# Two-layer transformer with sparse and forgetting attention and squared-ReLU MLP

A Trainium2 kernel in Tile, and a series of changes to it. Each change is traced through the code, then its result is given.

The kernel runs two layers over 256 tokens, kept as two 128-row tiles `X[t]`. `Weights` streams weight units by DMA into `raw` slots and splits all but the raw-kind ones into float32r `whi` and `wlo` tiles on Activation and DVE ahead of use; `mm3` forms each product from three matmuls accumulated in PSUM. Projections, scores, softmax and the output projection are interleaved by generators, and `sandwich` applies post-norm, residual and the transposed input of the next stage in up to three steps. Work is ordered by data dependencies and by slot rings per tag, in which a tile takes its slot at its first write. Inside the `manual_schedule` regions the named engines also keep code order.

## The kernel

This version passes the check below.

~~~python
from contextlib import ExitStack
import numpy as np
import concourse.bass as bass
import concourse.tile as tile
from concourse import mybir
F32 = mybir.dt.float32
F32R = mybir.dt.float32r
AF = mybir.ActivationFunctionType
OP = mybir.AluOpType
PSUM = bass.MemoryType.PSUM
P = 128
D = 1024
S = 256
NT = 2
DEPTH = 2
HD = 64
FF = 4096
NIN = 2848
NEG = -1e30
PRIO = 400
EPS = 1e-6
SEGS = ((0, 128, 0), (128, 384, 1))
GELU_C = 1.5957691216057308
C_ID, C_ROPE, C_SID, C_TRI, C_MASK, C_CM, C_M01, C_ROW, C_SEL, C_END = np.cumsum(
    [0, 128, 64, 32, 256, 256, 32, 32, 8, 8]).tolist()
def constants():
    c = np.zeros((P, C_END), np.float32)
    i = np.arange(P)
    c[:, C_ID:C_ID + P] = np.eye(P)
    causal = np.where(i[None, :] <= i[:, None], 0.0, NEG)
    c[:, C_MASK + 128:C_MASK + 256] = causal
    c[:, C_TRI:C_TRI + 128] = i[:, None] <= i[None, :]
    c[:, C_TRI + 128:C_TRI + 256] = 1.0
    inv = np.float32(500000.0) ** (-np.arange(8, dtype=np.float32) * np.float32(2.0) / np.float32(16.0))
    for t in range(NT):
        ang = (i + t * P).astype(np.float32)[:, None] * inv[None, :].astype(np.float32)
        o = C_ROPE + 32 * t
        c[:, o:o + 8] = c[:, o + 8:o + 16] = np.cos(ang)
        c[:, o + 16:o + 24] = -np.sin(ang)
        c[:, o + 24:o + 32] = np.sin(ang)
        ok = (16 * np.arange(16) + 31)[None, :] <= (i + t * P)[:, None]
        c[:, C_CM + 16 * t:C_CM + 16 * t + 16] = np.where(ok, 0.0, NEG)
        c[:, C_M01 + 16 * t:C_M01 + 16 * t + 16] = ok
    for h in range(8):
        c[16 * h:16 * h + 16, C_ROW + h] = 1.0
        c[h, C_SEL + h] = c[64 + h, C_SEL + h] = 1.0
    for m in range(32):
        c[m::32, C_SID + m] = 1.0
    return c
class Weights:
    LOADS, SPLITS = 7, 2
    def __init__(self, nc, pool, units):
        self.nc, self.pool, self.units = nc, pool, units
        self.raw, self.done = {}, {}
        self.loaded = self.cut = 0
    def load(self, upto):
        while self.loaded <= min(upto, len(self.units) - 1):
            i = self.loaded
            self.loaded += 1
            kind, shape, src = self.units[i]
            raw = self.pool.tile([P] + shape, F32, name="wraw", tag="raw", bufs=self.LOADS - self.SPLITS)
            self.nc.sync.dma_start(raw, src)
            self.raw[i] = raw
    def split(self, upto):
        while self.cut <= min(upto, len(self.units) - 1):
            i = self.cut
            self.cut += 1
            kind, shape, src = self.units[i]
            raw = self.raw.pop(i)
            if kind == "raw":
                self.done[i] = raw
                continue
            hi = self.pool.tile([P] + shape, F32R, name="whi", tag="whi", bufs=6)
            lo = self.pool.tile([P] + shape, F32R, name="wlo", tag="wlo", bufs=6)
            self.nc.scalar.activation(hi, raw, AF.Copy)
            self.nc.vector.tensor_sub(lo, raw, hi.bitcast(F32))
            self.done[i] = (hi, lo)
    def get(self, i):
        self.load(i + self.SPLITS)
        self.split(i + self.SPLITS)
        self.load(i + self.LOADS)
        return self.done.pop(i)
def body(tc, A, consts_in, out):
    with ExitStack() as ctx:
        sb = ctx.enter_context(tc.tile_pool(name="sb", bufs=1))
        wp = ctx.enter_context(tc.tile_pool(name="wp", bufs=1))
        pp = ctx.enter_context(tc.tile_pool(name="pp", bufs=1, space=PSUM))
        trunk(tc, A, consts_in, out, sb, wp, pp)
def trunk(tc, A, consts_in, out, sb, wp, pp):
    nc = tc.nc
    def psum(tag):
        return pp.tile([P, 512], F32, name=tag, tag=tag, bufs={"acc": 4, "s": 3, "o": 1}[tag])
    def small(shape, name, bufs=2):
        return sb.tile(shape, F32, name=name, tag=name, bufs=bufs)
    units, index = [], {}
    def add_unit(key, shape, src, kind="split"):
        index[key] = len(units)
        units.append((kind, shape, src))
    PARTS = [(0, 2), (2, 4), (4, 6), (6, 8)]
    FIRST = [(0, 1), (1, 2), (2, 4), (4, 6), (6, 8)]
    parts_of = lambda l, c: FIRST if (l, c) == (0, 0) else PARTS
    CHUNKS = [(512, 1024), (1024, 1312), (0, 512), (1312, 1824), (1824, 2336), (2336, 2848)]
    RIDES = {}
    seq = [(1, 2), (1, 3), (2, 0), (2, 1), (2, 2), (2, 3), (3, 0), (3, 1)]
    for j, cq in enumerate(seq):
        RIDES[cq] = ("kv"[j // 4], j % 4)
    for l in range(DEPTH):
        w_in = A["w_in"][l].rearrange("(k p) n -> p k n", p=P)
        for c, (a, b) in enumerate(CHUNKS):
            for q, (k0, k1) in enumerate(parts_of(l, c)):
                add_unit((l, "in", c, q), [k1 - k0, b - a], w_in[:, k0:k1, a:b])
                if (c, q) in RIDES:
                    s, j = RIDES[c, q]
                    w1 = A["cmp_w1_" + s][l].rearrange("(k p) n -> p k n", p=P)
                    add_unit((l, "w1" + s, j), [4, 256], w1[:, 4 * j:4 * j + 4, :], "raw")
        wo = A["w_out"][l].rearrange("(k p) n -> p k n", p=P)
        for k in range(8):
            add_unit((l, "out", k), [1, D], wo[:, k:k + 1, :])
        wu = A["w_up"][l].rearrange("(k p) n -> p k n", p=P)
        wd = A["w_down"][l].rearrange("(k p) n -> p k n", p=P)
        def up_units(fc):
            for q in range(4):
                add_unit((l, "up", fc, q), [2, 512],
                         wu[:, 2 * q:2 * q + 2, fc * 512:fc * 512 + 512])
        up_units(0)
        for fc in range(8):
            if fc < 7:
                up_units(fc + 1)
            for q in range(4):
                add_unit((l, "dn", fc, q), [1, D], wd[:, 4 * fc + q:4 * fc + q + 1, :])
    W = Weights(nc, wp, units)
    def weight(*key):
        return W.get(index[key])
    nc.scalar.preload_act_table_set("natural_log_exp_and_others")
    X = [sb.tile([P, D], F32, name=f"x{t}") for t in range(NT)]
    cst = sb.tile([P, C_END], F32, name="cst")
    ident = cst[:, C_ID:C_ID + P]
    xin = A["x"][0].rearrange("(t p) d -> t p d", p=P)
    grow = sb.tile([P, D], F32, name="grow", tag="gain", bufs=2)[0:1, :]
    nc.sync.dma_start(grow, A["g_pre_mix"][0:1, :])
    nc.sync.dma_start(cst[:, :P], consts_in[:, :P])
    for n in range(2):
        nc.sync.dma_start(X[0][:, n * 512:n * 512 + 512], xin[0][:, n * 512:n * 512 + 512])
    W.load(1)
    nc.sync.dma_start(X[1], xin[1])
    W.load(3)
    nc.sync.dma_start(cst[:, P:C_TRI], consts_in[:, P:C_TRI])
    W.load(4)
    eps_t = small([P, 1], "eps", 1)
    nc.vector.memset(eps_t, EPS)
    one_t = small([P, 1], "one", 1)
    nc.vector.memset(one_t, 1.0)
    ones_row = small([1, P], "ones_row", 1)
    nc.vector.memset(ones_row, 1.0)
    kst = {}
    kbd = sb.tile([P, 2, 2, 16], F32, name="kbd")
    nc.vector.memset(kbd, 0.0)
    for s in "kv":
        kst[s] = sb.tile([P, 16, 2, 16], F32, name="kst" + s)
        nc.vector.memset(kst[s][:, 8:, :, 15:16], 0.0)
    lf = [sb.tile([P, 72], F32, name=f"lf{t}") for t in range(NT)]
    for t in range(NT):
        nc.vector.memset(lf[t], 0.0)
    def load_gain(name, l):
        g = sb.tile([P, D], F32, name=name, tag="gain", bufs=2)
        nc.sync.dma_start(g, A[name][l].partition_broadcast(P))
        return g
    def load_params(l):
        rows = small([37, P], "rows", 1)
        nc.sync.dma_start(rows, A["rows"][l])
        bias = small([P, 96], "bias")
        nc.sync.dma_start(bias, A["bias"][l].partition_broadcast(P))
        w2t = small([P, 2, 2, 2, HD], "w2", 1)
        nc.sync.dma_start(w2t, A["w2"][l])
        return rows, bias, {"k": w2t[:, 0], "v": w2t[:, 1]}
    tokt = lambda name: sb.tile([P, 512], F32, name=name, tag="tok", bufs=4)
    def mm3(ps, a, b, start, stop, check=True):
        for j, (u, v) in enumerate(((0, 0), (0, 1), (1, 0))):
            nc.tensor.matmul(ps, a[u], b[v], start=start and j == 0, stop=stop and j == 2,
                             skip_group_check=not check)
    def split(src, dst):
        nc.scalar.activation(dst[0], src, AF.Copy)
        nc.vector.tensor_sub(dst[1], src, dst[0].bitcast(F32))
    def rsqrt_into(v, tag):
        y = small([P, 1], tag + "y", 4)
        nc.scalar.activation(y, v, AF.Ln, bias=eps_t)
        nc.scalar.activation(y, y, AF.Exp, scale=-0.5)
        t = small([P, 1], tag + "t", 4)
        nc.vector.tensor_scalar(t, v, EPS, -0.5, op0=OP.add, op1=OP.mult)
        nc.vector.scalar_tensor_tensor(t, y, t, y, op0=OP.mult, op1=OP.mult)
        r = small([P, 1], tag + "r", 4)
        nc.vector.scalar_tensor_tensor(r, t, 1.5, y, op0=OP.add, op1=OP.mult)
        return r
    def rstd_of_x(t, tag):
        junk = small([P, 512], "rl").bitcast(mybir.dt.bfloat16)
        ssq = small([P, 1], tag + "s")
        nc.scalar.activation(junk, X[t], AF.Square, scale=1.0 / 32.0, accum_out=ssq)
        return rsqrt_into(ssq, tag)
    def new_xT():
        return [sb.tile([P, 8, S], F32R, name=f"xT{j}", tag=f"xT{j}", bufs=1) for j in range(2)]
    half = lambda n: slice(n * 512, n * 512 + 512)
    def to_xT(t, n, xg, xT):
        ps = psum("s")
        for k in range(4):
            nc.tensor.transpose(ps[:, k * P:k * P + P], xg[:, k * P:k * P + P], ident)
        split(ps.rearrange("p (k n) -> p k n", k=4), [y[:, 4 * n:4 * n + 4, t * P:t * P + P] for y in xT])
    def pre_gain(g_post, g_next):
        xo = []
        for t in range(NT):
            xo.append(sb.tile([P, D], F32, name="xo", tag="xo", bufs=2))
            nc.vector.tensor_mul(xo[t], X[t], g_next)
        nc.vector.tensor_mul(g_next, g_next, g_post)
        return g_next, xo
    def sandwich(t, acc, g_post, pre=None, xT=None, r4=None, r2=None, store=None):
        sq = small([P, 2], "sq")
        m = small([P, D], "pm", 1)
        mg = small([P, D], "pmg", 1) if pre else None
        for n in range(2):
            junk = small([P, 512], "rl")
            nc.scalar.activation(junk, acc[n], AF.Square, scale=1.0 / 32.0, accum_out=sq[:, n:n + 1])
            if pre:
                nc.vector.tensor_mul(mg[:, half(n)], acc[n], pre[0][:, half(n)])
            else:
                nc.vector.tensor_mul(m[:, half(n)], acc[n], g_post[:, half(n)])
        v = small([P, 1], "ss")
        if r4 is None:
            nc.vector.tensor_add(v, sq[:, 0:1], sq[:, 1:2])
        else:
            nc.vector.tensor_scalar(v, sq[:, 0:1], sq[:, 1:2], r4, op0=OP.add, op1=OP.mult)
        r = rsqrt_into(v, "pn")
        if r2 is not None:
            rr = small([P, 1], "pnrr", 4)
            nc.vector.tensor_mul(rr, r, r2)
            r = rr
        if pre:
            xg = []
            for n in range(2):
                xg.append(tokt("xg"))
                for c in (0, 256):
                    a = n * 512 + c
                    nc.vector.scalar_tensor_tensor(xg[n][:, c:c + 256], mg[:, a:a + 256], r, pre[1][t][:, a:a + 256],
                                                   op0=OP.mult, op1=OP.add)
            yield
            for n in range(2):
                to_xT(t, n, xg[n], xT)
            yield
            for n in range(2):
                nc.vector.tensor_mul(m[:, half(n)], acc[n], g_post[:, half(n)])
        for n in range(2):
            nc.vector.scalar_tensor_tensor(X[t][:, half(n)], m[:, half(n)], r, X[t][:, half(n)],
                                           op0=OP.mult, op1=OP.add)
            if store is not None:
                nc.sync.dma_start(store[:, half(n)], X[t][:, half(n)])
        yield
    def rope(dst, src, t, nh):
        o = C_ROPE + 32 * t
        cc = cst[:, None, o:o + 16].to_broadcast([P, nh, 16])
        ns = cst[:, None, o + 16:o + 24].to_broadcast([P, nh, 8])
        sn = cst[:, None, o + 24:o + 32].to_broadcast([P, nh, 8])
        t1 = small([P, 8, 16], "rope1")[:, :nh, :]
        t2 = small([P, 8, 16], "rope2")[:, :nh, :]
        nc.vector.tensor_mul(t1[:, :, 0:8], src[:, :, 8:16], ns)
        nc.vector.tensor_mul(t1[:, :, 8:16], src[:, :, 0:8], sn)
        nc.vector.tensor_mul(t2, src[:, :, 0:16], cc)
        nc.vector.tensor_add(dst[:, :, 0:16], t2, t1)
    qT_tile = lambda name: sb.tile([P, 4, S], F32, name=name, tag="qT", bufs=3)
    heads = lambda x: x.rearrange("p (h d) -> p h d", d=HD)
    gps = [psum("acc") for n in range(2)]
    for n in range(2):
        nc.tensor.matmul(gps[n], ones_row, grow[:, half(n)], start=True, stop=True)
    xT = new_xT()
    for n in range(2):
        xg = tokt("xg")
        nc.vector.tensor_mul(xg, X[0][:, half(n)], gps[n])
        to_xT(0, n, xg, xT)
    selr = sb.tile([P, 8], F32R, name="selr")
    r_mix = [None, None]
    carry = None
    for l in range(DEPTH):
        first = l == 0
        if first:
            params = load_params(0)
            nc.sync.dma_start(cst[:, C_TRI:], consts_in[:, C_TRI:])
        rows, bias, w2 = params
        smT = small([P, 37], "smT", 1)
        posT = {"k": smT[:, 0:16], "v": smT[:, 16:32]}
        b1T = smT[:, 32:36]
        b2k = smT[:, 36:37]
        kv_tok, kS, kW, q_tok, q_rot = ([None] * 2 for _ in range(5))
        vS, vW, fV, gate = ([None] * 2 for _ in range(4))
        T = {}
        oT = {}
        accs = {}
        def dup(dst, src, r):
            nc.scalar.activation(dst.rearrange("p (h j d) -> p h j d", j=2, d=HD),
                                 heads(src)[:, :, None, :].to_broadcast([P, src.shape[1] // HD, 2, HD]),
                                 AF.Copy, scale=r)
        def evac0(t, ps):
            r = r_mix[t]
            kv_tok[t] = tokt("kv_tok")
            dup(kv_tok[t], ps[:, 0:256], r)
            kS[t] = small([P, 256], "kS")
            dup(kS[t], ps[:, 256:384], r)
            vS[t] = small([P, 128], "vS")
            nc.vector.tensor_scalar(vS[t], ps[:, 384:512], r, None, op0=OP.mult)
            rope(heads(kS[t]), heads(kS[t]), t, 4)
        def evac1(t, ps):
            r = r_mix[t]
            kW[t] = small([P, 256], "kW")
            dup(kW[t], ps[:, 0:128], r)
            z = small([P, 32], "z")
            nc.vector.scalar_tensor_tensor(z, ps[:, 256:288], r, bias[:, 0:32], op0=OP.mult, op1=OP.add)
            vW[t] = small([P, 128], "vW")
            nc.vector.tensor_scalar(vW[t], ps[:, 128:256], r, None, op0=OP.mult)
            zf = z[:, 24:32]
            a = small([P, 8], "absz")
            nc.vector.scalar_tensor_tensor(a, zf, -1.0, zf, op0=OP.mult, op1=OP.max)
            gate[t] = small([P, 24], "gate")
            nc.scalar.activation(gate[t], z[:, 0:24], AF.Exp, scale=-1.0)
            nc.scalar.activation(a, a, AF.Exp, scale=-1.0)
            nc.scalar.activation(a, a, AF.Ln, bias=one_t)
            m = small([P, 8], "minz")
            nc.vector.tensor_scalar(m, zf, 0.0, -8.0, op0=OP.min, op1=OP.mult)
            rope(heads(kW[t]), heads(kW[t]), t, 4)
            nc.vector.tensor_scalar(gate[t], gate[t], 1.0, None, op0=OP.add)
            nc.vector.reciprocal(gate[t], gate[t])
            for o in (0, 64):
                nc.vector.scalar_tensor_tensor(lf[t][:, o:o + 8], a, 8.0, m, op0=OP.mult, op1=OP.add)
        def evac2(t, ps):
            q_tok[t], q_rot[t] = tokt("q_tok"), tokt("q_rot")
            nc.scalar.activation(q_tok[t], ps, AF.Copy, scale=r_mix[t])
            nc.vector.tensor_scalar(q_rot[t], ps, r_mix[t], None, op0=OP.mult)
            rope(heads(q_rot[t]), heads(q_tok[t]), t, 8)
        def evac_tok(name):
            def f(t, ps):
                if name == "fV":
                    fV[t] = sb.tile([P, 512], F32, name="fV", tag="fV", bufs=2)
                    nc.scalar.activation(fV[t], ps, AF.Copy, scale=r_mix[t])
                else:
                    T[name, t] = tokt(name)
                    if t:
                        nc.scalar.activation(T[name, t], ps, AF.Copy, scale=r_mix[t])
                    else:
                        nc.vector.tensor_scalar(T[name, t], ps, r_mix[t], None, op0=OP.mult)
            return f
        def transpose_into(dst, src, t, eng):
            ps = psum("s")
            for j in range(4):
                nc.tensor.transpose(ps[:, j * P:j * P + P], src[:, j * P:j * P + P], ident)
            o = dst[:, :, t * P:t * P + P]
            i = ps.rearrange("p (j n) -> p j n", j=4)
            if eng:
                nc.scalar.activation(o, i, AF.Copy)
            else:
                nc.vector.tensor_copy(o, i)
        def k_transpose(src):
            ps = psum("s")
            for g in range(2):
                for t in range(NT):
                    nc.tensor.transpose(ps[:, g * S + t * P:g * S + t * P + P], src[t][:, g * P:g * P + P], ident)
            kT = small([P, 2, S], "kT")
            nc.scalar.activation(kT, ps.rearrange("p (g n) -> p g n", g=2), AF.Copy)
            return kT
        def gather_blocks(si):
            s = "kv"[si]
            ps = psum("s")
            for g in range(2):
                for t in range(NT):
                    nc.tensor.transpose(ps[:, g * S + t * P:g * S + t * P + P],
                                        kv_tok[t][:, (2 * si + g) * P:(2 * si + g) * P + P], ident)
            for g in range(2):
                src = ps[:, g * S:g * S + S].rearrange("p (c i j) -> p i c j", c=16, j=2)
                for j in range(2):
                    h = slice(j * HD, j * HD + HD)
                    nc.vector.tensor_add(kst[s][h, 0:8, g, :], src[h, :, :, j],
                                         posT[s][h, 0:8, None].to_broadcast([HD, 8, 16]))
                    nc.vector.tensor_add(kst[s][h, 8:16, g, 0:15], src[h, :, 1:16, j],
                                         posT[s][h, 8:16, None].to_broadcast([HD, 8, 15]))
        def hidden_part(s, q):
            if q == 0:
                T["hid"] = psum("o")
            w1 = weight(l, "w1" + s, q)
            for c in range(4):
                i = 4 * q + c
                nc.tensor.matmul(T["hid"][32 * c:32 * c + 32, :256],
                                 kst[s][:, i, :, :].rearrange("p g n -> p (g n)"), w1[:, c, :],
                                 start=q == 0, stop=q == 3, tile_position=(0, 32 * c))
            if q == 3:
                T["hs" + s] = small([P, 256], "hs")
                nc.vector.tensor_copy(T["hs" + s], T["hid"][:, :256])
        def hidden_T(s):
            si = "kv".index(s)
            pT = psum("s")
            for c in range(2):
                nc.tensor.matmul(pT[:, c * 32:c * 32 + 32], T["hs" + s][:, c * P:c * P + P],
                                 cst[:, C_SID:C_SID + 32], start=True, stop=True)
            u = small([P, 2, 32], "gu")
            nc.vector.tensor_add(u, pT[:, :64].rearrange("p (c n) -> p c n", c=2),
                                 b1T[:, 2 * si:2 * si + 2, None].to_broadcast([P, 2, 32]))
            z = small([P, 2, 32], "gz")
            nc.vector.tensor_mul(z, u, u)
            nc.vector.tensor_scalar(z, z, 0.044715, 1.0, op0=OP.mult, op1=OP.add)
            nc.vector.tensor_mul(z, z, u)
            nc.scalar.activation(z, z, AF.Exp, scale=-GELU_C)
            T["gu" + s], T["gz" + s] = u, z
        def hidden_gelu(s):
            u, z = T["gu" + s], T["gz" + s]
            nc.vector.tensor_scalar(z, z, 1.0, None, op0=OP.add)
            nc.vector.reciprocal(z, z)
            h = small([P, 2, 32], "gh")
            nc.vector.tensor_mul(h, u, z)
            T["gh" + s] = h
            if s == "v":
                hv = small([P, 2, 2, 4, 16], "hv", 1)
                for c in range(2):
                    nc.vector.tensor_copy(hv[:, c], h[:, c].rearrange("p (g n) -> p g n", g=2)[
                        :, :, None, :].to_broadcast([P, 2, 4, 16]))
                T["hv"] = hv
        def compressed_k():
            ps = psum("s")
            for c in range(2):
                nc.tensor.matmul(ps[:, 0:32], w2["k"][:, c].rearrange("p j d -> p (j d)"), T["ghk"][:, c, :],
                                 start=c == 0, stop=c == 1)
            for j in range(2):
                hh = slice(j * HD, j * HD + HD)
                nc.vector.tensor_scalar(kbd[hh, :, j, :], ps[hh, 0:32].rearrange("p (g n) -> p g n", g=2),
                                        b2k[hh], None, op0=OP.add)
        def compressed_v():
            ps = psum("s")
            for c in range(2):
                nc.tensor.matmul(ps[:, 0:128], T["hv"][:, c].rearrange("p g r n -> p (g r n)"),
                                 w2["v"][:, c].rearrange("p j d -> p (j d)"), start=c == 0, stop=c == 1)
            vf = small([P, 2, HD], "vf", 1)
            nc.vector.tensor_add(vf, ps[:, 0:128].rearrange("p (j d) -> p j d", j=2),
                                 bias[:, None, 32:96].to_broadcast([P, 2, HD]))
            vbig = small([P, 4, 2, HD], "vbig", 1)
            for p in range(4):
                nc.vector.tensor_mul(vbig[:, p], vf, cst[:, C_ROW + 2 * p:C_ROW + 2 * p + 2, None].to_broadcast(
                    [P, 2, HD]))
            T["vbig"] = vbig
        b8 = lambda x: x.to_broadcast([P, 8, 16])
        def compressed_scores(t):
            ps = psum("s")
            for p in range(4):
                nc.tensor.matmul(ps[:, p * 32:p * 32 + 32], T["qT"][:, p, t * P:t * P + P],
                                 kbd[:, p // 2].rearrange("p j n -> p (j n)"), start=True, stop=True)
            s = small([P, 8, 16], "cs")
            nc.vector.tensor_add(s, ps[:, :128].rearrange("p (h n) -> p h n", h=8),
                                 b8(cst[:, None, C_CM + 16 * t:C_CM + 16 * t + 16]))
            mx = small([P, 8], "cmx")
            nc.vector.tensor_reduce(mx, s, axis=mybir.AxisListType.X, op=OP.max)
            nc.vector.tensor_sub(s, s, b8(mx[:, :, None]))
            nc.scalar.activation(s, s, AF.Exp, scale=0.125)
            T["cs", t] = s
        def compressed_scale(t):
            s = T["cs", t]
            sm = small([P, 8], "csm")
            nc.vector.tensor_reduce(sm, s, axis=mybir.AxisListType.X, op=OP.add)
            nc.vector.reciprocal(sm, sm)
            nc.vector.tensor_mul(sm, sm, gate[t].rearrange("p (h b) -> p h b", b=3)[:, :, 0])
            nc.vector.tensor_mul(s, s, b8(cst[:, None, C_M01 + 16 * t:C_M01 + 16 * t + 16]))
            nc.vector.tensor_mul(s, s, b8(sm[:, :, None]))
        def compressed_T():
            ps2 = psum("s")
            for t in range(NT):
                nc.tensor.transpose(ps2[:, t * P:t * P + P], T["cs", t].rearrange("p h n -> p (h n)"), ident)
            T["pcT"] = small([P, S], "pcT", 1)
            nc.scalar.activation(T["pcT"], ps2[:, :S], AF.Copy)
        def forget_sums():
            ps = psum("s")
            nc.tensor.matmul(ps[:72, :S], lf[0], cst[:, C_TRI:C_TRI + S], start=True, stop=False)
            nc.tensor.matmul(ps[:72, P:S], lf[1], cst[:, C_TRI:C_TRI + P], start=False, stop=True)
            cum = sb.tile([72, S], F32R, name="cum", tag="cum", bufs=1)
            nc.scalar.activation(cum, ps[:72, :S], AF.Copy)
            nc.vector.tensor_sub(cum[64:72], ps[64:72, :S], cum[64:72].bitcast(F32))
            T["cum"] = cum
        def in_chunk(c, evac, by_token=False):
            n = CHUNKS[c][1] - CHUNKS[c][0]
            parts = parts_of(l, c)
            ps = [None, None]
            ws = {}
            def piece(t, k, hi, lo, k0):
                if k == 0:
                    ps[t] = psum("acc")
                mm3(ps[t][:, :n], [y[:, k, t * P:t * P + P] for y in xT], (hi[:, k - k0, :], lo[:, k - k0, :]),
                    k == 0, k == 7)
            if by_token:
                for t in range(NT):
                    for q, (k0, k1) in enumerate(parts):
                        if t == 0:
                            ws[q] = weight(l, "in", c, q)
                        for k in range(k0, k1):
                            piece(t, k, *ws[q], k0)
                            yield
                    evac(t, ps[t])
                    yield
                return
            for q, (k0, k1) in enumerate(parts):
                w = weight(l, "in", c, q)
                for k in range(k0, k1):
                    for t in range(NT):
                        piece(t, k, *w, k0)
                        yield
                if (c, q) in RIDES:
                    hidden_part(*RIDES[c, q])
                    yield
            for t in range(NT):
                evac(t, ps[t])
            yield
        def out_k(k, ts=(0, 1), w=None):
            hi, lo = w or weight(l, "out", k)
            kind = "nsa" if k < 4 else "fox"
            for t in ts:
                for n in range(2):
                    if k == 0:
                        accs[t, n] = psum("acc")
                    mm3(accs[t, n], [oT[kind, j][:, k % 4, t * P:t * P + P] for j in range(2)],
                        (hi[:, 0, half(n)], lo[:, 0, half(n)]), k == 0, k == 7)
                    yield
        done = set()
        def stream():
            def part(name, gen):
                yield from gen
                done.add(name)
            yield from part("c1", in_chunk(1, evac1))
            yield from part("c2", in_chunk(2, evac2))
            yield from part("c3", in_chunk(3, evac_tok("fq")))
            yield from part("c4", in_chunk(4, evac_tok("fk")))
            yield from part("c5", in_chunk(5, evac_tok("fV")))
            for k in range(5):
                while ("o", k) not in done:
                    yield "wait"
                yield from part(("out", k), out_k(k))
        st_gen = stream()
        def fill(n):
            for _ in range(n):
                if next(st_gen, "end") in ("wait", "end"):
                    return
        def fill_to(name):
            while name not in done:
                assert next(st_gen, "end") not in ("wait", "end")
        def scores(e):
            kind, pair, par, (qT, kT, g, br, V, cols) = e[:4]
            h = slice(par * HD, par * HD + HD)
            ps = psum("s")
            for o, n, q0 in ((0, 128, 0), (128, 256, 128)):
                d = ps[:, o:o + n]
                nc.tensor.matmul(d, T[qT][h, pair, q0:q0 + P], T[kT][h, g, 0:n], start=True, stop=kind == "nsa")
                if kind == "fox":
                    i = 2 * pair + par
                    nc.tensor.matmul(d, selr[:72, i:i + 1].to_broadcast([72, P]), T["cum"][:, 0:n],
                                     start=False, stop=True)
            p = small([P, 384], "pr", 3)
            st = small([P, 4], "st", 4)
            for a, b, t in SEGS:
                nc.vector.tensor_tensor_reduce(
                    out=p[:, a:b], in0=ps[:, a:b], in1=cst[:, C_MASK + 256 - (b - a):C_MASK + 256], op0=OP.add, op1=OP.min,
                    scale=-0.125, scalar=3.0e38, accum_out=st[:, t:t + 1])
            for a, b, t in SEGS:
                nc.scalar.activation(p[:, a:b], p[:, a:b], AF.Exp, scale=-1.0, bias=st[:, t:t + 1],
                                     accum_out=st[:, 2 + t:3 + t])
            return p, st
        def scale(e, p, st):
            kind, pair, par, (qT, kT, g, br, V, cols) = e[:4]
            nc.vector.reciprocal(st[:, 2:4], st[:, 2:4])
            for a, b, t in SEGS:
                if br is None:
                    nc.vector.tensor_scalar(p[:, a:b], p[:, a:b], st[:, 2 + t:3 + t], None, op0=OP.mult)
                else:
                    c = 3 * (2 * pair + par) + br
                    nc.vector.tensor_scalar(p[:, a:b], p[:, a:b], st[:, 2 + t:3 + t], gate[t][:, c:c + 1],
                                            op0=OP.mult, op1=OP.mult)
        def probs_T(p, eng):
            ps = psum("s")
            for a in (0, 128, 256):
                nc.tensor.transpose(ps[:, a:a + P], p[:, a:a + P], ident)
            pT = small([P, 384], "prT", 3)
            if eng:
                nc.scalar.activation(pT, ps[:, :384], AF.Copy)
            else:
                nc.vector.tensor_copy(pT, ps[:, :384])
            return pT
        def pv(o, pTs, V, cols, first, last):
            for kb in range(2):
                for par in range(2):
                    h = slice(par * HD, par * HD + HD)
                    c = cols[par]
                    if kb == 0:
                        nc.tensor.matmul(o[h, 0:S], V[0][:, c:c + HD], pTs[par][:, 0:S],
                                         start=first, stop=False, skip_group_check=True)
                    else:
                        nc.tensor.matmul(o[h, P:S], V[1][:, c:c + HD], pTs[par][:, S:S + P],
                                         start=False, stop=last, skip_group_check=True)
        def o_evac(o, kind, pair):
            if (kind, 0) not in oT:
                for j in range(2):
                    oT[kind, j] = sb.tile([P, 4, S], F32R, name="oT", tag=f"act{j}", bufs=2)
            split(o[:, :S], [oT[kind, j][:, pair, :] for j in range(2)])
            done.add(("o", pair + (0 if kind == "nsa" else 4)))
        if first:
            for m in range(2):
                xg = tokt("xg")
                nc.vector.tensor_mul(xg, X[1][:, half(m)], gps[m])
                to_xT(1, m, xg, xT)
            for t in range(NT):
                r_mix[t] = rstd_of_x(t, "rm")
        if first:
            for _ in in_chunk(0, evac0):
                pass
        else:
            with tc.manual_schedule(engines={mybir.EngineType.PE}):
                for n, _ in enumerate(in_chunk(0, evac0, by_token=True)):
                    if n == 6:
                        urgent(carry[1])
                        for t in range(NT):
                            next(carry[t])
                            r_mix[t] = rstd_of_x(t, "rm")
        ps = psum("s")
        nc.tensor.transpose(ps[:, :37], rows, ident[:37, :37])
        nc.vector.tensor_copy(smT, ps[:, :37])
        if first:
            nc.scalar.activation(selr, cst[:, C_SEL:C_SEL + 8], AF.Copy)
        fill(2)
        gather_blocks(0)
        fill(3)
        gather_blocks(1)
        fill(2)
        T["kS"] = k_transpose(kS)
        fill_to("c1")
        fill(3)
        T["kW"] = k_transpose(kW)
        forget_sums()
        fill_to("c2")
        g_post = load_gain("g_post_mix", l)
        g_pre2 = load_gain("g_pre_mlp", l)
        T["qT"], T["qR"] = qT_tile("qT"), qT_tile("qrT")
        fill(2)
        hidden_T("k")
        fill(1)
        for t in range(NT):
            transpose_into(T["qR"], q_rot[t], t, 1)
        fill(1)
        hidden_gelu("k")
        for t in range(NT):
            transpose_into(T["qT"], q_tok[t], t, t)
        fill(1)
        compressed_k()
        nsa_subs = lambda p: [("qR", "kS", p // 2, 1, vS, [(p // 2) * HD] * 2),
                              ("qR", "kW", p // 2, 2, vW, [(p // 2) * HD] * 2)]
        fox_subs = lambda p: [("fqT", "fkT", p, None, fV, [2 * p * HD, 2 * p * HD + HD])]
        flat = []
        for kind, subs in (("nsa", nsa_subs), ("fox", fox_subs)):
            for pair in range(4):
                ss = subs(pair)
                for si, sub in enumerate(ss):
                    for par in range(2):
                        flat.append((kind, pair, par, sub, si == 0, si == len(ss) - 1))
        def fox_T(which):
            T[which + "T"] = qT_tile(which + "T")
            for t in range(NT):
                transpose_into(T[which + "T"], T[which, t], t, t)
        side = {0: lambda: compressed_scores(0), 1: lambda: (compressed_scale(0), compressed_scores(1)),
                2: lambda: compressed_scale(1), 3: compressed_T,
                4: lambda: (fill_to("c3"), hidden_T("v")), 5: lambda: hidden_gelu("v"),
                6: compressed_v, 7: lambda: fox_T("fq"),
                15: lambda: (fill_to("c4"), fox_T("fk")), 17: lambda: fill_to("c5")}
        SIDE_FILL = 1
        st = {}
        o = None
        for i in range(len(flat) + 4):
            if 0 <= i - 1 < len(flat):
                scale(flat[i - 1], *st[i - 1])
            if i < len(flat):
                st[i] = scores(flat[i])
            fill(1 if i < 16 else 1)
            if i in side:
                side[i]()
                fill(1)
            if 0 <= i - 2 < len(flat):
                p = st[i - 2][0]
                st[i - 2] = probs_T(p, i % 2)
            fill(1)
            j = i - 3
            if 0 <= j < len(flat) and flat[j][2] == 1:
                kind, pair, par, sub, first_sub, last_sub = flat[j]
                if first_sub:
                    o = psum("o")
                extra = last_sub and kind == "nsa"
                pv(o, [st.pop(j - 1), st.pop(j)], sub[4], sub[5], first_sub, last_sub and not extra)
                if extra:
                    nc.tensor.matmul(o[:, :S], T["vbig"][:, pair].rearrange("p j d -> p (j d)"), T["pcT"],
                                     start=False, stop=True, skip_group_check=True)
                if last_sub:
                    o_evac(o, kind, pair)
            if i >= 12 or i % 2:
                fill(1)
        for k in range(5):
            fill_to(("out", k))
        pre = pre_gain(g_post, g_pre2)
        wl = [weight(l, "out", k) for k in (5, 6, 7)]
        xT = new_xT()
        def out_last(t, n):
            for k in (5, 6, 7):
                hi, lo = wl[k - 5]
                mm3(accs[t, n], [oT["fox", j][:, k % 4, t * P:t * P + P] for j in range(2)],
                    (hi[:, 0, half(n)], lo[:, 0, half(n)]), False, k == 7)
        def urgent(gen):
            with tc.high_priority(offset=PRIO):
                next(gen)
        pe_order = ExitStack()
        pe_order.enter_context(tc.manual_schedule(engines={mybir.EngineType.PE}))
        steps = [sandwich(t, [accs[t, 0], accs[t, 1]], g_post, pre, xT) for t in range(NT)]
        out_last(0, 0)
        out_last(0, 1)
        urgent(steps[0])
        out_last(1, 0)
        urgent(steps[0])
        out_last(1, 1)
        urgent(steps[1])
        g_post2 = load_gain("g_post_mlp", l)
        last_l = l == DEPTH - 1
        if not last_l:
            gpre = load_gain("g_pre_mix", l + 1)
            params = load_params(l + 1)
        r2s, r4s = [], []
        def row_factors():
            for t in range(NT):
                r = rstd_of_x(t, "rp")
                for tag, rs in (("r2", r2s), ("r4", r4s)):
                    x = small([P, 1], tag, 4)
                    nc.vector.tensor_mul(x, r, r)
                    rs.append(x)
                    r = x
        def up(fc, then=None):
            a = [sb.tile([P, 4, S], F32R, name="aT", tag=f"act{j}", bufs=2) for j in range(2)]
            ps = [psum("s") for _ in range(2)]
            for q in range(4):
                w = weight(l, "up", fc, q)
                for k in (2 * q, 2 * q + 1):
                    for b in range(4):
                        d = ps[b // 2][:, (b % 2) * S:(b % 2) * S + S]
                        mm3(d, [y[:, k % 2, b * P:b * P + P] for y in w], [y[:, k, :] for y in xT],
                            k == 0 and b % 2 == 0, k == 7, check=False)
                if then is not None and q == 1:
                    then()
            for b2 in range(2):
                rl = small([P, 512], "rl")
                nc.scalar.activation(rl, ps[b2], AF.Relu)
                h2 = tokt("h2")
                nc.vector.scalar_tensor_tensor(h2, ps[b2], 0.0, rl, op0=OP.max, op1=OP.mult)
                d = [y[:, 2 * b2:2 * b2 + 2, :].rearrange("p b n -> p (b n)") for y in a]
                nc.scalar.activation(d[0], rl, AF.Square)
                nc.vector.tensor_sub(d[1], h2, d[0].bitcast(F32))
            return a
        def up0():
            a = [sb.tile([P, 4, S], F32R, name="aT", tag=f"act{j}", bufs=2) for j in range(2)]
            ws = [None] * 4
            h2 = [None, None]
            def products(t, ps, k0, k1):
                for k in range(k0, k1):
                    if ws[k // 2] is None:
                        ws[k // 2] = weight(l, "up", 0, k // 2)
                    w = ws[k // 2]
                    mm3(ps, [y[:, k, t * P:t * P + P] for y in xT], [y[:, k % 2, :] for y in w], k == 0, k == 7)
            def square(t, ps):
                rl = small([P, 512], "rl")
                nc.scalar.activation(rl, ps, AF.Relu)
                h2[t] = tokt("h2")
                nc.vector.scalar_tensor_tensor(h2[t], ps, 0.0, rl, op0=OP.max, op1=OP.mult)
            def turn(t):
                ps = psum("s")
                for b in range(4):
                    nc.tensor.transpose(ps[:, b * P:b * P + P], h2[t][:, b * P:b * P + P], ident)
                split(ps.rearrange("p (b n) -> p b n", b=4), [y[:, :, t * P:t * P + P] for y in a])
            ps0 = psum("s")
            products(0, ps0, 0, 7)
            urgent(steps[1])
            products(0, ps0, 7, 8)
            square(0, ps0)
            next(steps[0])
            next(steps[1])
            ps1 = psum("s")
            products(1, ps1, 0, 4)
            turn(0)
            products(1, ps1, 4, 8)
            square(1, ps1)
            return a, lambda: turn(1)
        ys = {}
        act, then = up0()
        for fc in range(8):
            if fc < 7:
                nxt = up(fc + 1, then)
                then = None
            if fc == 0:
                row_factors()
            def down(t, n, k, w):
                if fc == 0 and k == 0:
                    ys[t, n] = psum("acc")
                mm3(ys[t, n], [act[j][:, k, t * P:t * P + P] for j in range(2)],
                    (w[0][:, 0, half(n)], w[1][:, 0, half(n)]), fc == 0 and k == 0, fc == 7 and k == 3)
            if fc < 7:
                for k in range(4):
                    w = weight(l, "dn", fc, k)
                    for t in range(NT):
                        for n in range(2):
                            down(t, n, k, w)
                act = nxt
                continue
            pre = None
            if not last_l:
                xT = new_xT()
                pre = pre_gain(g_post2, gpre)
            ws = [None] * 4
            steps = [sandwich(t, [ys[t, 0], ys[t, 1]], g_post2, pre, xT, r4s[t], r2s[t],
                              out[0].rearrange("(t p) d -> t p d", p=P)[t] if last_l else None) for t in range(NT)]
            for t in range(NT):
                for n in range(2):
                    for k in range(4):
                        if ws[k] is None:
                            ws[k] = weight(l, "dn", fc, k)
                        down(t, n, k, ws[k])
                    if t == 1 and n == 0 and not last_l:
                        urgent(steps[0])
                urgent(steps[t])
            pe_order.close()
            carry = None if last_l else steps
_BIG = ["x", "w_in", "cmp_w1_k", "cmp_w1_v", "w_out", "w_up", "w_down",
        "g_pre_mix", "g_post_mix", "g_pre_mlp", "g_post_mlp"]
def layouts(a):
    r = {k: np.ascontiguousarray(a[k]) for k in _BIG}
    w = r["w_in"]
    r["w_in"] = np.concatenate([w[:, :, :1304], w[:, :, 2840:], w[:, :, 1304:2840]], axis=2)
    r["rows"] = np.concatenate([a["cmp_pos_k"].reshape(DEPTH, 16, P), a["cmp_pos_v"].reshape(DEPTH, 16, P),
                                a["cmp_b1_k"].reshape(DEPTH, 2, P), a["cmp_b1_v"].reshape(DEPTH, 2, P),
                                np.concatenate([a["cmp_b2_k"]] * 2, axis=1).reshape(DEPTH, 1, P)], axis=1)
    r["bias"] = np.concatenate([a["b_nsa_gate"], a["b_forget"], a["cmp_b2_v"]], axis=1)
    w2 = [a[k].reshape(DEPTH, 2, P, 1, HD).transpose(0, 2, 1, 3, 4) for k in ("cmp_w2_k", "cmp_w2_v")]
    r["w2"] = np.stack([np.concatenate([x, x], axis=3) for x in w2], axis=2)
    r["consts"] = constants()
    return {k: np.ascontiguousarray(v) for k, v in r.items()}
def kernel(**inputs):
    import concourse.bacc as bacc
    from concourse.bass_utils import run_bass_kernel_spmd
    nc = bacc.Bacc("TRN2", target_bir_lowering=False, num_devices=1)
    arrays, aps = {}, {}
    for name, a in layouts({k: np.asarray(v) for k, v in inputs.items()}).items():
        arrays[f"in_{name}_dram"] = a
        aps[name] = nc.dram_tensor(f"in_{name}_dram", a.shape, F32, kind="ExternalInput").ap()
    out = nc.dram_tensor("out_0_dram", (1, S, D), F32, kind="ExternalOutput").ap()
    with tile.TileContext(nc) as tc:
        body(tc, aps, aps["consts"], out)
    r = run_bass_kernel_spmd(nc, [arrays], core_ids=[0])
    return r.results[0]["out_0_dram"]
~~~

## The check

Each version is built for the chip and then run in the instruction-level simulator with its race detector on. The run must end, and the outputs must be finite and agree with the reference within bounds. A version can fail by a data race (a PSUM bank conflict among them), a semaphore race, a deadlock, NaN or inf, wrong values, a read of memory that it has not written, or a refusal by the build. The simulator fills memory that was never written with NaN and refuses most reads of bytes that still belong to an earlier tile. Tile gives a tile its slot at its first write; tiles of one tag take their slots in the order in which the code first writes them, while other ready work may be reordered; a deadlock over slots is found when the kernel is built.

## Change 1, to the kernel above

~~~diff
--- before.py
+++ after.py
@@ -18,6 +18,8 @@
 NIN = 2848
 NEG = -1e30
 PRIO = 400
+TOK, WBUFS, RBUFS = 5, 8, 4
+ORDERED = {mybir.EngineType.PE, mybir.EngineType.DVE, mybir.EngineType.Activation}
 EPS = 1e-6
 SEGS = ((0, 128, 0), (128, 384, 1))
 GELU_C = 1.5957691216057308
@@ -58,7 +60,7 @@
             i = self.loaded
             self.loaded += 1
             kind, shape, src = self.units[i]
-            raw = self.pool.tile([P] + shape, F32, name="wraw", tag="raw", bufs=self.LOADS - self.SPLITS)
+            raw = self.pool.tile([P] + shape, F32, name="wraw", tag="raw", bufs=RBUFS)
             self.nc.sync.dma_start(raw, src)
             self.raw[i] = raw
     def split(self, upto):
@@ -207,21 +209,22 @@
     def pre_gain(g_post, g_next):
         xo = []
         for t in range(NT):
-            xo.append(sb.tile([P, D], F32, name="xo", tag="xo", bufs=2))
+            xo.append(sb.tile([P, D], F32, name="xo", tag="qT", bufs=3))
             nc.vector.tensor_mul(xo[t], X[t], g_next)
         nc.vector.tensor_mul(g_next, g_next, g_post)
         return g_next, xo
     def sandwich(t, acc, g_post, pre=None, xT=None, r4=None, r2=None, store=None):
         sq = small([P, 2], "sq")
-        m = small([P, D], "pm", 1)
-        mg = small([P, D], "pmg", 1) if pre else None
+        m, mg = [None, None], [None, None]
         for n in range(2):
             junk = small([P, 512], "rl")
             nc.scalar.activation(junk, acc[n], AF.Square, scale=1.0 / 32.0, accum_out=sq[:, n:n + 1])
             if pre:
-                nc.vector.tensor_mul(mg[:, half(n)], acc[n], pre[0][:, half(n)])
+                mg[n] = tokt("mg")
+                nc.vector.tensor_mul(mg[n], acc[n], pre[0][:, half(n)])
             else:
-                nc.vector.tensor_mul(m[:, half(n)], acc[n], g_post[:, half(n)])
+                m[n] = tokt("m")
+                nc.vector.tensor_mul(m[n], acc[n], g_post[:, half(n)])
         v = small([P, 1], "ss")
         if r4 is None:
             nc.vector.tensor_add(v, sq[:, 0:1], sq[:, 1:2])
@@ -235,19 +238,20 @@
         if pre:
             xg = []
             for n in range(2):
-                xg.append(tokt("xg"))
+                xg.append(mg[n])
                 for c in (0, 256):
                     a = n * 512 + c
-                    nc.vector.scalar_tensor_tensor(xg[n][:, c:c + 256], mg[:, a:a + 256], r, pre[1][t][:, a:a + 256],
-                                                   op0=OP.mult, op1=OP.add)
+                    nc.vector.scalar_tensor_tensor(xg[n][:, c:c + 256], mg[n][:, c:c + 256], r,
+                                                   pre[1][t][:, a:a + 256], op0=OP.mult, op1=OP.add)
             yield
             for n in range(2):
                 to_xT(t, n, xg[n], xT)
             yield
             for n in range(2):
-                nc.vector.tensor_mul(m[:, half(n)], acc[n], g_post[:, half(n)])
+                m[n] = tokt("m")
+                nc.vector.tensor_mul(m[n], acc[n], g_post[:, half(n)])
         for n in range(2):
-            nc.vector.scalar_tensor_tensor(X[t][:, half(n)], m[:, half(n)], r, X[t][:, half(n)],
+            nc.vector.scalar_tensor_tensor(X[t][:, half(n)], m[n], r, X[t][:, half(n)],
                                            op0=OP.mult, op1=OP.add)
             if store is not None:
                 nc.sync.dma_start(store[:, half(n)], X[t][:, half(n)])
@@ -608,12 +612,12 @@
             for _ in in_chunk(0, evac0):
                 pass
         else:
-            with tc.manual_schedule(engines={mybir.EngineType.PE}):
+            with tc.manual_schedule(engines=ORDERED):
                 for n, _ in enumerate(in_chunk(0, evac0, by_token=True)):
                     if n == 6:
-                        urgent(carry[1])
+                        urgent(carry)
+                        next(carry)
                         for t in range(NT):
-                            next(carry[t])
                             r_mix[t] = rstd_of_x(t, "rm")
         ps = psum("s")
         nc.tensor.transpose(ps[:, :37], rows, ident[:37, :37])
@@ -708,7 +712,7 @@
             with tc.high_priority(offset=PRIO):
                 next(gen)
         pe_order = ExitStack()
-        pe_order.enter_context(tc.manual_schedule(engines={mybir.EngineType.PE}))
+        pe_order.enter_context(tc.manual_schedule(engines=ORDERED))
         steps = [sandwich(t, [accs[t, 0], accs[t, 1]], g_post, pre, xT) for t in range(NT)]
         out_last(0, 0)
         out_last(0, 1)
@@ -823,7 +827,9 @@
                         urgent(steps[0])
                 urgent(steps[t])
             pe_order.close()
-            carry = None if last_l else steps
+            if not last_l:
+                next(steps[0])
+                carry = steps[1]
 _BIG = ["x", "w_in", "cmp_w1_k", "cmp_w1_v", "w_out", "w_up", "w_down",
         "g_pre_mix", "g_post_mix", "g_pre_mlp", "g_post_mlp"]
 def layouts(a):
~~~

This change orders PE, DVE and Activation by code in the manual regions, moves `mg` and `m` into the `tok` ring and `xo` into the `qT` ring, cuts `raw` to four slots, and advances `steps[0]` before the next layer. Two things are to be checked: whether every `tok` first write finds a slot freed by earlier ordered work, and whether four `raw` slots suffice for the load-ahead.

`urgent(steps[0])` first writes two `mg` tiles in `tok`; its second call transposes them on PE. `urgent(steps[1])` takes the other two of four slots. `h2[0]` and four `m` tiles follow. Tile 0's `mg` is read by transposes coded before `out_last(1, 1)`, tile 1's by transposes coded before `square(0)`, and each `m` ends at the `X[t]` update next in DVE order, so each first write finds a slot from earlier work. At the layer boundary `next(steps[0])` reads `ys[0, 0]` and `ys[0, 1]` ahead of `in_chunk(0)`. Two `acc` slots come free, and PE reaches the transposes at `n == 6`.

`get(i)` splits through i+2 and loads through i+7, so five units want four `raw` slots. The fifth DMA waits for unit i+3, which already owns a slot and is split in `get(i + 1)`; DMAs are outside `ORDERED`. A raw-kind unit v is read by `hidden_part` right after `get(v)`, two calls before unit v+4 is split. In `up0` four held units and two split ahead fill six of six `whi` slots, the last three taken from `out` 5 to 7, last read in `out_last(1, 1)`, coded earlier on PE. The tiles whose `qT` slots the first `xo` pair takes are read by `scores` calls coded before `pre_gain`; at the layer end `xo` also takes the slot of an earlier `xo`, last read in `sandwich`, coded before that `pre_gain`. On the ordered engines no wait points forward.

Verdict: it passes the check.

Result: the version passed the check.

## Change 2, on top of change 1

~~~diff
--- before.py
+++ after.py
@@ -50,7 +50,7 @@
         c[m::32, C_SID + m] = 1.0
     return c
 class Weights:
-    LOADS, SPLITS = 7, 2
+    LOADS, SPLITS = 8, 4
     def __init__(self, nc, pool, units):
         self.nc, self.pool, self.units = nc, pool, units
         self.raw, self.done = {}, {}
@@ -60,7 +60,7 @@
             i = self.loaded
             self.loaded += 1
             kind, shape, src = self.units[i]
-            raw = self.pool.tile([P] + shape, F32, name="wraw", tag="raw", bufs=RBUFS)
+            raw = self.pool.tile([P] + shape, F32, name="wraw", tag="raw", bufs=self.LOADS - self.SPLITS)
             self.nc.sync.dma_start(raw, src)
             self.raw[i] = raw
     def split(self, upto):
@@ -175,7 +175,7 @@
         w2t = small([P, 2, 2, 2, HD], "w2", 1)
         nc.sync.dma_start(w2t, A["w2"][l])
         return rows, bias, {"k": w2t[:, 0], "v": w2t[:, 1]}
-    tokt = lambda name: sb.tile([P, 512], F32, name=name, tag="tok", bufs=4)
+    tokt = lambda name: sb.tile([P, 512], F32, name=name, tag="tok", bufs=TOK)
     def mm3(ps, a, b, start, stop, check=True):
         for j, (u, v) in enumerate(((0, 0), (0, 1), (1, 0))):
             nc.tensor.matmul(ps, a[u], b[v], start=start and j == 0, stop=stop and j == 2,
~~~

This change sets `LOADS, SPLITS` to 8 and 4, which leaves `raw` at four slots, and gives the `tok` ring five slots. Two things are to be checked: whether the weights held in `up0` and by the by-token `in_chunk`, plus four split ahead, fit the six `whi` and `wlo` slots under `ORDERED`, and whether raw-kind units leave enough `raw` slots for the loads that follow.

`up0` keeps the four `up` units of chunk 0 in `ws` until `products(1, ps1, 4, 8)`, because both token tiles read them. With `SPLITS` at 4, its third `weight` call splits the third unit of chunk 1. Six `whi` slots are then held, by four units of chunk 0 and two of chunk 1, and `nc.scalar.activation(hi, raw, AF.Copy)` for the seventh waits. The first release needs `products(1, ps1, 0, 4)`, which reads the `xT` columns that `to_xT` writes in `urgent(steps[1])`. That copy is also on Activation, coded behind the waiting one, and `ORDERED` keeps it there. The slot waits for the products, the products for `xT`, and `xT` for the slot.

The by-token `in_chunk` wants seven too, four held and three ahead, the fourth ahead being raw-kind; it belongs to layer 1, so layer 0's `up0` is met first.

When split unit u is cut among the rides, raw-kind units u-3 and u-1 are unread. Two of four `raw` slots remain, so that place holds. The `whi` circle does not open.

Verdict: it deadlocks.

Result: the version deadlocked.

~~~text
DeadlockException: Deadlock detected!
Tile whi_1777 (needed by I-1779, InstActivation from kernel.py::77) is waiting for a slot of tag 'whi' (without tag= or offset=, a tile's tag is its name) of pool 'wp' (bufs=6); all of that tag's slots are held by whi_1503, whi_1622, whi_1628, whi_1634, whi_1753, whi_1765.
Tile g_pre_mix_1742 (needed by I-1743, InstDMACopy from kernel.py::168) is waiting for a slot of tag 'gain' of pool 'sb' (bufs=2); all of that tag's slots are held by g_post_mix_608, g_post_mlp_1740.
Tile wraw_1781 (needed by I-1782, InstDMACopy from kernel.py::64) is waiting for a slot of tag 'raw' of pool 'wp' (bufs=4); all of that tag's slots are held by wraw_1632, wraw_1638, wraw_1757, wraw_1769.
If the tiles on a line above must be live at the same time, raise bufs= for their tag or give some of them another tag.
[cut]
~~~

## Change 3, on top of change 1

~~~diff
--- before.py
+++ after.py
@@ -60,7 +60,7 @@
             i = self.loaded
             self.loaded += 1
             kind, shape, src = self.units[i]
-            raw = self.pool.tile([P] + shape, F32, name="wraw", tag="raw", bufs=RBUFS)
+            raw = self.pool.tile([P] + shape, F32, name="wraw", tag="raw", bufs=self.LOADS - self.SPLITS)
             self.nc.sync.dma_start(raw, src)
             self.raw[i] = raw
     def split(self, upto):
@@ -72,8 +72,8 @@
             if kind == "raw":
                 self.done[i] = raw
                 continue
-            hi = self.pool.tile([P] + shape, F32R, name="whi", tag="whi", bufs=6)
-            lo = self.pool.tile([P] + shape, F32R, name="wlo", tag="wlo", bufs=6)
+            hi = self.pool.tile([P] + shape, F32R, name="whi", tag="whi", bufs=WBUFS)
+            lo = self.pool.tile([P] + shape, F32R, name="wlo", tag="wlo", bufs=WBUFS)
             self.nc.scalar.activation(hi, raw, AF.Copy)
             self.nc.vector.tensor_sub(lo, raw, hi.bitcast(F32))
             self.done[i] = (hi, lo)
@@ -175,7 +175,7 @@
         w2t = small([P, 2, 2, 2, HD], "w2", 1)
         nc.sync.dma_start(w2t, A["w2"][l])
         return rows, bias, {"k": w2t[:, 0], "v": w2t[:, 1]}
-    tokt = lambda name: sb.tile([P, 512], F32, name=name, tag="tok", bufs=4)
+    tokt = lambda name: sb.tile([P, 512], F32, name=name, tag="tok", bufs=TOK)
     def mm3(ps, a, b, start, stop, check=True):
         for j, (u, v) in enumerate(((0, 0), (0, 1), (1, 0))):
             nc.tensor.matmul(ps, a[u], b[v], start=start and j == 0, stop=stop and j == 2,
~~~

This change returns `raw` to five slots, raises `whi` and `wlo` from six slots to eight, and gives `tok` five. Two things are to be checked: whether all SBUF tiles together still fit the usable bytes per partition, and whether each ordered first write in the `whi`, `wlo` and `tok` rings depends only on releases that precede it.

`sb` holds `xT0`, `xT1`, `act0` and `act1` at 32 KiB, `qT` with `xo` 12, `tok` 10, `X` and `gain` 16, `pr` and `prT` 9, `rl`, `fV`, `kT`, the two `kst` and `kS` with `kW` 4 each, `cst` 3.2, and the small tags 21.4 with every slot rounded up to 32 bytes: 123.6 KiB. `wp` has 5 + 8 + 8 slots of 4 KiB, 84 KiB. The sum, 207.6, lies inside the 208 KiB that the Trainium skill's page "SBUF — State Buffer" leaves usable.

In `up0` four held units and two split ahead use six of eight `whi` and `wlo` slots. The by-token `in_chunk` also needs four and two, and the `dn` units it replaces are read by `down` calls coded earlier on PE.

In `tok`, `mg` ends at PE transposes coded before `square(0)`, each `m` at its `X[t]` update, and `h2[0]` at `turn(0)`, before `square(1)`. Five slots are refilled only from earlier releases.

Verdict: it passes the check.

Result: the version passed the check.

## Change 4, on top of change 3

~~~diff
--- before.py
+++ after.py
@@ -18,8 +18,10 @@
 NIN = 2848
 NEG = -1e30
 PRIO = 400
-TOK, WBUFS, RBUFS = 5, 8, 4
-ORDERED = {mybir.EngineType.PE, mybir.EngineType.DVE, mybir.EngineType.Activation}
+LASTK = 4
+UPK = 7
+TOK, WBUFS, RBUFS = 6, 8, 4
+ORDERED = {mybir.EngineType.PE}
 EPS = 1e-6
 SEGS = ((0, 128, 0), (128, 384, 1))
 GELU_C = 1.5957691216057308
@@ -50,17 +52,18 @@
         c[m::32, C_SID + m] = 1.0
     return c
 class Weights:
-    LOADS, SPLITS = 7, 2
+    LOADS, SPLITS = 8, 4
     def __init__(self, nc, pool, units):
         self.nc, self.pool, self.units = nc, pool, units
         self.raw, self.done = {}, {}
         self.loaded = self.cut = 0
+        self.held, self.late = False, None
     def load(self, upto):
         while self.loaded <= min(upto, len(self.units) - 1):
             i = self.loaded
             self.loaded += 1
             kind, shape, src = self.units[i]
-            raw = self.pool.tile([P] + shape, F32, name="wraw", tag="raw", bufs=self.LOADS - self.SPLITS)
+            raw = self.pool.tile([P] + shape, F32, name="wraw", tag="raw", bufs=RBUFS)
             self.nc.sync.dma_start(raw, src)
             self.raw[i] = raw
     def split(self, upto):
@@ -78,10 +81,22 @@
             self.nc.vector.tensor_sub(lo, raw, hi.bitcast(F32))
             self.done[i] = (hi, lo)
     def get(self, i):
+        if self.held:
+            self.late = i
+        else:
+            self.ahead(i)
+        return self.done.pop(i)
+    def ahead(self, i):
         self.load(i + self.SPLITS)
         self.split(i + self.SPLITS)
         self.load(i + self.LOADS)
-        return self.done.pop(i)
+    def hold(self):
+        self.held, self.late = True, None
+    def resume(self):
+        self.held = False
+        if self.late is not None:
+            for i in range(self.cut - self.SPLITS, self.late + 1):
+                self.ahead(i)
 def body(tc, A, consts_in, out):
     with ExitStack() as ctx:
         sb = ctx.enter_context(tc.tile_pool(name="sb", bufs=1))
@@ -222,7 +237,7 @@
             if pre:
                 mg[n] = tokt("mg")
                 nc.vector.tensor_mul(mg[n], acc[n], pre[0][:, half(n)])
-            else:
+            if n == 0 or not pre:
                 m[n] = tokt("m")
                 nc.vector.tensor_mul(m[n], acc[n], g_post[:, half(n)])
         v = small([P, 1], "ss")
@@ -231,6 +246,9 @@
         else:
             nc.vector.tensor_scalar(v, sq[:, 0:1], sq[:, 1:2], r4, op0=OP.add, op1=OP.mult)
         r = rsqrt_into(v, "pn")
+        if pre:
+            m[1] = tokt("m")
+            nc.vector.tensor_mul(m[1], acc[1], g_post[:, half(1)])
         if r2 is not None:
             rr = small([P, 1], "pnrr", 4)
             nc.vector.tensor_mul(rr, r, r2)
@@ -247,9 +265,6 @@
             for n in range(2):
                 to_xT(t, n, xg[n], xT)
             yield
-            for n in range(2):
-                m[n] = tokt("m")
-                nc.vector.tensor_mul(m[n], acc[n], g_post[:, half(n)])
         for n in range(2):
             nc.vector.scalar_tensor_tensor(X[t][:, half(n)], m[n], r, X[t][:, half(n)],
                                            op0=OP.mult, op1=OP.add)
@@ -531,7 +546,7 @@
             yield from part("c3", in_chunk(3, evac_tok("fq")))
             yield from part("c4", in_chunk(4, evac_tok("fk")))
             yield from part("c5", in_chunk(5, evac_tok("fV")))
-            for k in range(5):
+            for k in range(LASTK):
                 while ("o", k) not in done:
                     yield "wait"
                 yield from part(("out", k), out_k(k))
@@ -616,6 +631,7 @@
                 for n, _ in enumerate(in_chunk(0, evac0, by_token=True)):
                     if n == 6:
                         urgent(carry)
+                        W.resume()
                         next(carry)
                         for t in range(NT):
                             r_mix[t] = rstd_of_x(t, "rm")
@@ -698,14 +714,14 @@
                     o_evac(o, kind, pair)
             if i >= 12 or i % 2:
                 fill(1)
-        for k in range(5):
+        for k in range(LASTK):
             fill_to(("out", k))
         pre = pre_gain(g_post, g_pre2)
-        wl = [weight(l, "out", k) for k in (5, 6, 7)]
+        wl = [weight(l, "out", k) for k in range(LASTK, 8)]
         xT = new_xT()
         def out_last(t, n):
-            for k in (5, 6, 7):
-                hi, lo = wl[k - 5]
+            for k in range(LASTK, 8):
+                hi, lo = wl[k - LASTK]
                 mm3(accs[t, n], [oT["fox", j][:, k % 4, t * P:t * P + P] for j in range(2)],
                     (hi[:, 0, half(n)], lo[:, 0, half(n)]), False, k == 7)
         def urgent(gen):
@@ -719,6 +735,7 @@
         urgent(steps[0])
         out_last(1, 0)
         urgent(steps[0])
+        W.hold()
         out_last(1, 1)
         urgent(steps[1])
         g_post2 = load_gain("g_post_mlp", l)
@@ -777,9 +794,10 @@
                     nc.tensor.transpose(ps[:, b * P:b * P + P], h2[t][:, b * P:b * P + P], ident)
                 split(ps.rearrange("p (b n) -> p b n", b=4), [y[:, :, t * P:t * P + P] for y in a])
             ps0 = psum("s")
-            products(0, ps0, 0, 7)
+            products(0, ps0, 0, UPK)
             urgent(steps[1])
-            products(0, ps0, 7, 8)
+            W.resume()
+            products(0, ps0, UPK, 8)
             square(0, ps0)
             next(steps[0])
             next(steps[1])
@@ -825,11 +843,11 @@
                         down(t, n, k, ws[k])
                     if t == 1 and n == 0 and not last_l:
                         urgent(steps[0])
+                        next(steps[0])
+                        W.hold()
                 urgent(steps[t])
             pe_order.close()
-            if not last_l:
-                next(steps[0])
-                carry = steps[1]
+            carry = None if last_l else steps[1]
 _BIG = ["x", "w_in", "cmp_w1_k", "cmp_w1_v", "w_out", "w_up", "w_down",
         "g_pre_mix", "g_post_mix", "g_pre_mlp", "g_post_mlp"]
 def layouts(a):
~~~

This change orders only PE, splits four units ahead with `hold` and `resume` pausing the lookahead, moves `m` earlier in `sandwich`, starts `out_last` at `LASTK`, and resizes `tok` and `raw`. Two things are to be checked: whether every unit that `get` pops while held is already in `done`, and whether six `tok` slots cover the `mg` and `m` tiles live across both `sandwich` generators.

`weight(l, "out", 7)` splits four ahead, so the four `up` units of chunk 0 are in `done` before `W.hold()`. While held, `products(0, ps0, 0, UPK)` covers k = 0 to 6 and pops exactly those four. `W.resume()` then calls `ahead` from `self.cut - self.SPLITS`, the first of them, through the fourth, and chunk 1 is split. At the layer end all four `dn` units are fetched at t = 0, together splitting the four units of the next `in_chunk(0)`. The hold starts at t = 1, and `n == 6` follows k = 6, whose `get` is the fourth. Every pop finds its unit. `out` 4 to 7 plus four `up` units fill eight of eight `whi` slots.

With `pre`, a first stage writes four `tok` tiles. `steps[0]` takes four of six; its two `mg` are read by transposes coded before `out_last(1, 1)`. `steps[1]` uses the two free slots and those two, leaving four `m` and two `mg`: six. The next `to_xT` frees the `mg` before `h2[0]` is written, so six cover both generators.

Verdict: it passes the check.

Result: the version passed the check.

## Change 5, to the kernel above

~~~diff
--- before.py
+++ after.py
@@ -18,6 +18,7 @@
 NIN = 2848
 NEG = -1e30
 PRIO = 400
+ORDERED = {mybir.EngineType.PE, mybir.EngineType.DVE, mybir.EngineType.Activation}
 EPS = 1e-6
 SEGS = ((0, 128, 0), (128, 384, 1))
 GELU_C = 1.5957691216057308
@@ -608,12 +609,12 @@
             for _ in in_chunk(0, evac0):
                 pass
         else:
-            with tc.manual_schedule(engines={mybir.EngineType.PE}):
+            with tc.manual_schedule(engines=ORDERED):
                 for n, _ in enumerate(in_chunk(0, evac0, by_token=True)):
                     if n == 6:
-                        urgent(carry[1])
+                        urgent(carry)
+                        next(carry)
                         for t in range(NT):
-                            next(carry[t])
                             r_mix[t] = rstd_of_x(t, "rm")
         ps = psum("s")
         nc.tensor.transpose(ps[:, :37], rows, ident[:37, :37])
@@ -708,7 +709,7 @@
             with tc.high_priority(offset=PRIO):
                 next(gen)
         pe_order = ExitStack()
-        pe_order.enter_context(tc.manual_schedule(engines={mybir.EngineType.PE}))
+        pe_order.enter_context(tc.manual_schedule(engines=ORDERED))
         steps = [sandwich(t, [accs[t, 0], accs[t, 1]], g_post, pre, xT) for t in range(NT)]
         out_last(0, 0)
         out_last(0, 1)
@@ -823,7 +824,9 @@
                         urgent(steps[0])
                 urgent(steps[t])
             pe_order.close()
-            carry = None if last_l else steps
+            if not last_l:
+                next(steps[0])
+                carry = steps[1]
 _BIG = ["x", "w_in", "cmp_w1_k", "cmp_w1_v", "w_out", "w_up", "w_down",
         "g_pre_mix", "g_post_mix", "g_pre_mlp", "g_post_mlp"]
 def layouts(a):
~~~

This change adds DVE and Activation to the code-ordered engines in both manual regions and runs the last stage of `steps[0]` before the next layer, carrying only `steps[1]`. Two things are to be checked: whether the `acc` slots that `in_chunk(0)` needs are released by work ordered before its matmuls, and whether each ordered weight split finds a `whi` and `wlo` slot without waiting on later work.

Four `ys` tiles hold the four `acc` slots when layer 0's last `down` ends. Tile 0's last reader is the `m` multiply by `g_post`, which now stands in `next(steps[0])`, after `pe_order.close()` and before `in_chunk(0)` is emitted. It needs `ys[0, n]`, the gain, and the one `pm` slot, whose earlier tile ended at an `X[t]` update. Two `acc` slots come free, for `ps[0]` and `ps[1]`. PE runs the seven steps up to `n == 6`, `urgent(carry)` transposes tile 1, and DVE's `tensor_sub` in `split` gets its input before tile 1's `m` in DVE order. No edge points back.

`up0` holds four units and `SPLITS` adds two: six of six. On entry `out` 5 to 7 and two `up` units fill five, and the seventh tile takes the slot of `out` 5, last read in `out_last(1, 1)`, coded earlier on PE. The by-token `in_chunk` also needs four and two, and its last four slots come from `dn` units whose last reads, at t = 1 and n = 1, precede it on PE. Each split starts from past releases.

Verdict: it passes the check.

Result: the version passed the check.

## Change 6, on top of change 3

~~~diff
--- before.py
+++ after.py
@@ -60,7 +60,7 @@
             i = self.loaded
             self.loaded += 1
             kind, shape, src = self.units[i]
-            raw = self.pool.tile([P] + shape, F32, name="wraw", tag="raw", bufs=self.LOADS - self.SPLITS)
+            raw = self.pool.tile([P] + shape, F32, name="wraw", tag="raw", bufs=RBUFS)
             self.nc.sync.dma_start(raw, src)
             self.raw[i] = raw
     def split(self, upto):
@@ -209,7 +209,7 @@
     def pre_gain(g_post, g_next):
         xo = []
         for t in range(NT):
-            xo.append(sb.tile([P, D], F32, name="xo", tag="qT", bufs=3))
+            xo.append(sb.tile([P, D], F32, name="xo", tag="xo", bufs=2))
             nc.vector.tensor_mul(xo[t], X[t], g_next)
         nc.vector.tensor_mul(g_next, g_next, g_post)
         return g_next, xo
~~~

This change cuts the `raw` ring from five slots to four and moves `xo` from the shared `qT` ring to its own two-slot tag. Two things are to be checked: whether four `raw` slots let the loads ahead proceed without a circular wait, and whether the SBUF tiles, with `xo` counted separately and `whi` and `wlo` at eight slots, fit the usable bytes per partition.

`get(i)` splits through i+2 and loads through i+7. Five loaded units then want four `raw` slots, and the fifth DMA waits for unit i+3, which already owns a slot and is split in `get(i + 1)`. DMAs are not in `ORDERED`, and a raw-kind unit v is read right after `get(v)`, before unit v+4 is split. There is no circle here.

`xo` now has two slots of its own, `[P, D]` float32 at 4 KiB each. `sb` then holds `xT0`, `xT1`, `act0` and `act1` at 32 KiB, `qT` 12, `tok` 10, `X`, `gain` and `xo` 24, `pr` and `prT` 9, `rl`, `fV`, `kT`, the two `kst` and `kS` with `kW` 4 each, `cst` 3.2, and the small tags 21.4 with slots rounded up to 32 bytes: 131.6 KiB. `wp` needs 4 + 8 + 8 slots of 4 KiB, 80 KiB. The sum is 211.6, and the Trainium skill's page "SBUF — State Buffer" leaves 224 - 16 = 208 KiB. Pool `wp` has no room, so the build stops at allocation.

Verdict: the build refuses it.

Result: the version was refused by the build.

~~~text
ValueError: Not enough space for pool "wp" with 80 kb per partition, max_allocated=0 in MemoryType.SB. There was 76.28125 kb per partition left
  Pool allocated at kernel.py:88
  line 857, in kernel: body(tc, aps, aps["consts"], out)
  line 86, in body: with ExitStack() as ctx:
~~~

## Change 7, to the kernel above

~~~diff
--- before.py
+++ after.py
@@ -18,6 +18,7 @@
 NIN = 2848
 NEG = -1e30
 PRIO = 400
+ORDERED = {mybir.EngineType.PE, mybir.EngineType.DVE, mybir.EngineType.Activation}
 EPS = 1e-6
 SEGS = ((0, 128, 0), (128, 384, 1))
 GELU_C = 1.5957691216057308
@@ -608,7 +609,7 @@
             for _ in in_chunk(0, evac0):
                 pass
         else:
-            with tc.manual_schedule(engines={mybir.EngineType.PE}):
+            with tc.manual_schedule(engines=ORDERED):
                 for n, _ in enumerate(in_chunk(0, evac0, by_token=True)):
                     if n == 6:
                         urgent(carry[1])
@@ -708,7 +709,7 @@
             with tc.high_priority(offset=PRIO):
                 next(gen)
         pe_order = ExitStack()
-        pe_order.enter_context(tc.manual_schedule(engines={mybir.EngineType.PE}))
+        pe_order.enter_context(tc.manual_schedule(engines=ORDERED))
         steps = [sandwich(t, [accs[t, 0], accs[t, 1]], g_post, pre, xT) for t in range(NT)]
         out_last(0, 0)
         out_last(0, 1)
~~~

This change adds DVE and Activation to the engines held to code order in both manual-schedule regions, leaving the `carry` calls where they are. Two things are to be checked: whether the weights held in `up0` plus those split ahead fit the six `whi` and `wlo` slots, and whether the `acc` slots needed by the first `in_chunk(0)` matmuls are released without depending on work ordered behind those matmuls.

`up0` holds four units in `ws`, and `SPLITS` of 2 adds two: six of six `whi` and `wlo` slots. The last three slots come from `out` 5 to 7, last read in `out_last(1, 1)`, coded earlier on PE. The by-token `in_chunk` also needs four and two, after `down` has read the `dn` units. The weights fit.

At the layer end `ys[0, 0]`, `ys[0, 1]`, `ys[1, 0]` and `ys[1, 1]` hold all four `acc` slots, and both generators still owe the `m` multiply that reads them. Those calls stand at `n == 6`, after seven steps of `in_chunk(0)`. The first matmul of that chunk needs an `acc` slot, so it waits for `next(carry[0])`. On DVE that multiply stands behind `urgent(carry[1])`, whose `split` issues `tensor_sub` on transposed PSUM. Those transposes are on PE, coded behind the seven steps.

The circle closes: matmul waits for slot, slot for DVE multiply, multiply for `tensor_sub`, `tensor_sub` for PE transposes, transposes for the matmul. With DVE held to code order, nothing can break it.

Verdict: it deadlocks.

Result: the version deadlocked.

~~~text
DeadlockException: Deadlock detected!
Tile acc_3511 (needed by I-3512, InstMatmult from kernel.py::180) is waiting for a slot of tag 'acc' (without tag= or offset=, a tile's tag is its name) of pool 'pp' (bufs=4); all of that tag's slots are held by acc_2036, acc_2040, acc_2044, acc_2048.
Tile whi_3651 (needed by I-3653, InstActivation from kernel.py::76) is waiting for a slot of tag 'whi' (without tag= or offset=, a tile's tag is its name) of pool 'wp' (bufs=6); all of that tag's slots are held by whi_3379, whi_3388, whi_3505, whi_3518, whi_3530, whi_3542.
Tile wraw_3655 (needed by I-3656, InstDMACopy from kernel.py::63) is waiting for a slot of tag 'raw' of pool 'wp' (bufs=5); all of that tag's slots are held by wraw_3392, wraw_3509, wraw_3522, wraw_3534, wraw_3546.
[cut]
~~~
